# A change to a kernel

A Trainium2 kernel in raw Bass. Each change is traced through the code before it is run; then its result is given, and at the end why.

## The inputs

From the reference program:

~~~python
D_MODEL = 1024
BATCH = 1
SEQ = 1024
DEPTH = 1
CHUNK = 64
HEAD_DIM = 64
SB_HEADS = D_MODEL // 4 // HEAD_DIM
SB_WIDTH = SB_HEADS * HEAD_DIM
SB_BLOCK = 128
LRU_WIDTH = D_MODEL // 2
LRU_BLOCKS = 8
LRU_BLOCK_DIM = LRU_WIDTH // LRU_BLOCKS
LRU_C = 8.0
CONV_WIDTH = 4
SWA_HEADS = D_MODEL // 4 // HEAD_DIM
SWA_KV_HEADS = 2
SWA_GROUP = SWA_HEADS // SWA_KV_HEADS
SWA_WIDTH = SWA_HEADS * HEAD_DIM
SWA_KV_WIDTH = SWA_KV_HEADS * HEAD_DIM
WINDOW = 128
WINDOW_CHUNKS = WINDOW // CHUNK
REL_BUCKETS = 32
REL_MAX_DIST = 128
D_MIX = SB_WIDTH + LRU_WIDTH + SWA_WIDTH
D_IN = 3 * SB_WIDTH + 2 * LRU_WIDTH + SWA_WIDTH + 2 * SWA_KV_WIDTH
D_FF = 4 * D_MODEL
EPS = 1e-6
NEG_INF = -1e30
kernel_name = "hymba_style_sb_rglru_swa_encoder"
_drawn_inputs = setup_inputs
def setup_inputs(seed: int = 0) -> dict:
    key = jax.random.key(seed)
    ks = jax.random.split(key, 20)
    f32 = jnp.float32
    L = DEPTH
    def nrm(k, shape, scale):
        return jax.random.normal(k, shape, f32) * scale
    def gain(k, shape):
        return 1.0 + 0.05 * jax.random.normal(k, shape, f32)
    a0 = jax.random.uniform(ks[10], (L, LRU_WIDTH), f32, 0.9, 0.999)
    return {
        "x": jax.random.normal(ks[0], (BATCH, SEQ, D_MODEL), f32),
        "g_pre_mix": gain(ks[1], (L, D_MODEL)),
        "w_in": nrm(ks[2], (L, D_MODEL, D_IN), D_MODEL ** -0.5),
        "conv_w": nrm(ks[3], (L, CONV_WIDTH, LRU_WIDTH), CONV_WIDTH ** -0.5),
        "conv_b": nrm(ks[4], (L, LRU_WIDTH), 0.01),
        "lru_wa": nrm(ks[5], (L, LRU_BLOCKS, LRU_BLOCK_DIM, LRU_BLOCK_DIM), LRU_BLOCK_DIM ** -0.5),
        "lru_ba": nrm(ks[6], (L, LRU_WIDTH), 0.01),
        "lru_wx": nrm(ks[7], (L, LRU_BLOCKS, LRU_BLOCK_DIM, LRU_BLOCK_DIM), LRU_BLOCK_DIM ** -0.5),
        "lru_bx": nrm(ks[8], (L, LRU_WIDTH), 0.01),
        "lru_lambda": jnp.log(a0) - jnp.log1p(-a0),
        "swa_sinks": nrm(ks[9], (L, SWA_HEADS), 0.5),
        "rel_bias": nrm(ks[11], (REL_BUCKETS, SWA_HEADS), 0.5),
        "g_group": gain(ks[12], (L, D_MIX)),
        "w_out": nrm(ks[13], (L, D_MIX, D_MODEL), D_MIX ** -0.5),
        "g_post_mix": gain(ks[14], (L, D_MODEL)),
        "g_pre_mlp": gain(ks[15], (L, D_MODEL)),
        "w_ff_in": nrm(ks[16], (L, D_MODEL, D_FF), D_MODEL ** -0.5),
        "w_ff_out": nrm(ks[17], (L, D_FF, D_MODEL), D_FF ** -0.5),
        "g_post_mlp": gain(ks[18], (L, D_MODEL)),
    }
def setup_inputs(seed=0):
    import zlib
    import numpy as np
    out = dict(_drawn_inputs(seed))
    spreads = {}
    factors = {'lru_ba': 41.591, 'lru_bx': 29.392, 'swa_sinks': 200.0}
    for name, (base, spread) in spreads.items():
        noise = np.random.default_rng([zlib.crc32(name.encode()), seed]).standard_normal(out[name].shape)
        drawn = base * np.exp(spread * noise) if base else spread * noise
        out[name] = __import__('jax').numpy.asarray(drawn.astype(out[name].dtype))
    for name, factor in factors.items():
        out[name] = (out[name] * factor).astype(out[name].dtype)
    return out
~~~

## The kernel

This version passes the check below. Parts that the changes do not touch are left out, as marked.

~~~python
import math
from contextlib import ExitStack
import numpy as np
import concourse.bass as bass
from concourse import mybir
F32 = mybir.dt.float32
F32R = mybir.dt.float32r
U32 = mybir.dt.uint32
ALU = mybir.AluOpType
ACT = mybir.ActivationFunctionType
AX_X = mybir.AxisListType.X
P = 128
BANK = 512
S = 1024
D = 1024
HEAD = 64
CHUNK = 64
DFF = 4 * D
# ... lines 19 to 27 left out
TOK = S // P
# ... lines 29 to 36 left out
CHUNK_FF = 1024
STAGES = 2 * DFF // CHUNK_FF
PRODUCTS = 7
P1, P2, P6, P5, P7, P3, P4 = range(PRODUCTS)
FRESH = (P1, P2, P5)
A_SLOTS, B_SLOTS = 3, 4
COLUMNS = {"g_pre_mix": KD, "g_pre_mlp": KD, "g_group": KD, "conv_w": CONV_WIDTH * LRU_TILES,
# ... lines 44 to 54 left out
def encoder_layer(nc, x, w_in, lru_wa, lru_wx, swa_sinks, rel_bias, w_out, g_post_mix, w_ff_in,
# ... lines 56 to 58 left out
    with ExitStack() as ctx:
        K = 1024
        base = (nc.sbuf_base + 31) // 32 * 32
        ACT_AT, W_AT, STAGE_AT, Y_AT, X_AT, WORK_AT, CONST_AT = (
# ... lines 63 to 65 left out
        def at(name, shape, offset, dt=F32):
            return nc.alloc_sbuf_tensor_at(name, shape, dt, offset=offset)
# ... lines 68 to 71 left out
        def sem(name):
            return ctx.enter_context(nc.semaphore(name))
# ... lines 74 to 80 left out
        sb_r = (at("sb_r0", [P, S], ACT_AT + 32 * K), at("sb_r1", [P, S], ACT_AT + 36 * K),
                at("sb_r2", [P, S], X_AT + 32 * K))
        sb_mask = at("sb_mask", [P, S], X_AT + 36 * K)
# ... lines 84 to 90 left out
        ut = (at("ut0", [P, KD, BANK], X_AT + 16 * K), at("ut1", [P, KD, BANK], ACT_AT + 48 * K))
        h_back = (at("h_back0", [P, 4, D], X_AT + 16 * K), at("h_back1", [P, 4, D], ACT_AT + 48 * K))
        a_sum = at("a_sum", [P, 4, BANK], W_AT)
        junk_late = at("junk_late", [P, D], W_AT)
        b_op = at("b_op", [P, B_SLOTS, 2, 2, BANK], W_AT + 8 * K, F32R)
        a_op = at("a_op", [P, A_SLOTS, 2, 2, BANK], ACT_AT, F32R)
        wq21 = at("wq21", [P, 4, BANK], X_AT)
        wq12 = at("wq12", [P, 4, BANK], X_AT + 8 * K)
        wq22 = at("wq22", [P, 4, BANK], ACT_AT + 32 * K)
        w_sum = at("w_sum", [P, 4, BANK], ACT_AT + 40 * K)
        wq11 = at("wq11", [P, 4, BANK], X_AT + 32 * K)
        w_hi = at("w_hi", [P, 2, 2048], W_AT, F32R)
        w_lo = at("w_lo", [P, 2, 2048], W_AT + 16 * K, F32R)
        stage = at("stage", [P, 2, 1024], STAGE_AT)
        y = at("y", [P, TOK, D], Y_AT)
        xr = at("xr", [P, 10, S], X_AT)
        f_hi = at("f_hi", [P, OUT_K, S], X_AT, F32R)
# ... lines 108 to 114 stand in the diff
                      at("out_gained3", [P, 2, D], ACT_AT + 32 * K))
        work = at("work", [P, 6, S], WORK_AT)
        ident = const("ident", P)
        ones = const("ones", 1)
        rs_row = const("rs_row", S)
        bias_band = const("bias_band", 2 * P)
        columns_c = const("columns_c", sum(COLUMNS.values()))
        first = [sum(list(COLUMNS.values())[:i]) for i in range(len(COLUMNS))]
        g_pre_mix_c, g_pre_mlp_c, g_group_c, conv_w_c, conv_b_c, ba_c, bx_c, lam_c = (
            columns_c[:, at:at + width] for at, width in zip(first, COLUMNS.values()))
# ... lines 125 to 132 left out
        sumsq_b = const("sumsq_b", TOK)
# ... lines 134 to 148 left out
        ps = ctx.enter_context(nc.psum_tensor("ps", [P, 8, BANK], F32))
        wt_slots = (work[:, 4, :], work[:, 5, :], rs_row)
# ... lines 151 to 168 left out
        sumsq_ready, rs0_ready, rstd_ready = (
            sem("sumsq_ready"), sem("rs0_ready"), sem("rstd_ready"))
# ... lines 171 to 201 left out
        wq_loaded = [sem(f"wq_loaded{i}") for i in range(4)]
        a_hi_ready, a_lo_ready, b_hi_ready, b_lo_ready = (
            sem("a_hi_ready"), sem("a_lo_ready"), sem("b_hi_ready"), sem("b_lo_ready"))
        half_done, product_done = sem("half_done"), sem("product_done")
# ... lines 206 to 213 stand in the diff
        block = ctx.enter_context(nc.Block())
        def proj_bank(g, n, half):
            return 2 * n + half + (4 if g == 1 else 0)
        CQ, C_KV = 6, 7
# ... lines 218 to 229 left out
               work[:, 2, :], work[:, 3, :]]
        def w_slot(t, slot, kind):
            v = t[:, slot, :]
            return (v.rearrange("p (k n) -> p k n", k=KD) if kind == "in"
# ... lines 234 to 241 stand in the diff
            return 1 + max(GAINED.index((i, c)) for c in range(2))
        def gained_rows(i):
            return y_gained[(0, 1, 0, 2)[i // 2]][:, i % 2, :]
        def h_rows(i):
# ... lines 246 to 274 left out
        def slot_free(eng, g):
            if 2 <= g < N_IN + 2:
                eng.wait_ge(proj_ready, 4 * (g - 1))
            elif g >= N_IN + 2:
# ... lines 279 to 302 left out
            return WINDOW_ROWS + FILL_UNITS.index(u)
        def bank_out(n):
            return 7 if n < N_EARLY else 4 + (n - N_EARLY + 3) % 4
# ... lines 306 to 311 stand in the diff
            n, kk = divmod(half, 2)
            if kk:
                eng.wait_ge(product_done, 2 * n + 2)
            else:
                eng.wait_ge(half_done, n + 1)
        def act_reads(n):
            count = 0
            for s, i in (divmod(m, PRODUCTS) for m in range(n)):
                if i in (P1, P6, P5, P4) and (s % 2 == 0 or s == 1):
                    count += 2
            return count
        def dve_reads(n):
            count = 0
# ... lines 325 to 330 stand in the diff
            return 4 * (s // 2) + F_ORDER.index(name) + 1
        IN_SUMS = ("T2", "S2", "T3", "S3", "S4", "T4", "T1")
        SUMS = (IN_SUMS, ("T2", "S1", *IN_SUMS[1:]))
        LAST_SUMS = ("T2", "S1", "S2", "T3", "S3", "T4", "S4")
        def sum_count(s, name):
# ... lines 336 to 339 left out
            if s == 0 and name == "T2":
                return 2
            ahead = 2 + sum(len(SUMS[r % 2]) for r in range(s))
            return ahead + (SUMS[s % 2] if s < STAGES - 1 else LAST_SUMS).index(name) + 1
        @block.sync
        def _(sp):
            def half_granule(dst, src, piece, slot):
                if not (isinstance(piece, int) and piece < 2):
                    sp.wait_ge(w_lo_ready, piece - 1)
                sp.dma_start(dst, src).then_inc(stage_loaded[slot], 16)
# ... lines 350 to 422 left out
            sp.dma_start(rs_row[:, :], g_post_mix.partition_broadcast(P)).then_inc(rows_loaded, 16)
# ... lines 424 to 428 left out
            def block_of(s, i, j):
                at_chunk = CHUNK_FF * (s // 2)
                if s % 2:
                    rows, cols = at_chunk + BANK * i, BANK * j
                    w = w_ff_out[0]
                else:
                    rows, cols = BANK * i, at_chunk + BANK * j
                    w = w_ff_in[0]
                return w[rows:rows + BANK, cols:cols + BANK].rearrange("(k p) n -> p k n", p=P)
# ... lines 438 to 450 left out
            sp.dma_start(rs_row[:, :], g_post_mlp.partition_broadcast(P)).then_inc(rows_loaded, 16)
            for s in range(1, STAGES):
                sp.wait_ge(b_lo_ready, halves(s - 1, P7))
# ... lines 454 to 456 left out
                sp.wait_ge(b_lo_ready, halves(s - 1, P3))
                sp.dma_start(wq22[:, :, :], block_of(s, 1, 1)).then_inc(wq_loaded[3], 16)
                sp.wait_ge(b_lo_ready, halves(s - 1, P4))
                sp.dma_start(wq21[:, :, :], block_of(s, 1, 0)).then_inc(wq_loaded[2], 16)
            for i in range(TOK):
                sp.wait_ge(h_stored[i], 16)
            sp.wait_ge(a_lo_ready, halves(STAGES - 2, P4))
# ... lines 464 to 470 stand in the diff
                    sp.wait_ge(out_ready, FINAL.index(i) + 1)
                sp.dma_start(out[0, P * i:P * (i + 1), :], y[:, i, :]).then_inc(out_stored, 16)
            sp.wait_ge(out_stored, 16 * TOK)
        @block.gpsimd
        def _(pool):
# ... lines 476 to 480 left out
            after(nc.gpsimd.memset(ident[:, :], 0.0))
            nc.gpsimd.affine_select(out=ident[:, :], in_=ident[:, :], compare_op=ALU.not_equal,
# ... lines 483 to 492 left out
            for c in range(LRU_TILES):
# ... lines 494 to 499 left out
                after(nc.gpsimd.tensor_scalar(poly, poly, 0.044715, 1.0, ALU.mult, ALU.add))
                nc.gpsimd.tensor_tensor(poly, poly, g, ALU.mult).then_inc(gelu_poly, 1)
            def sum_squares(grp, tiles):
                pool.wait_ge(grp_sq, sum(len(x) for x in GROUPS[:grp + 1]))
                while len(tiles) > 1:
                    for a, b in zip(tiles[0::2], tiles[1::2]):
                        ins = nc.gpsimd.tensor_tensor(a, a, b, ALU.add)
# ... lines 507 to 530 left out
            for i in range(TOK - 1):
# ... lines 532 to 534 left out
                nc.gpsimd.tensor_tensor(gained_rows(i), y[:, i, :], rs_row[:, :],
                                        ALU.mult).then_inc(y_gain_done, 1)
        @block.tensor
        def _(pe):
            def three_passes(dst, stat, mov, first, last, chained=False):
                nc.tensor.matmul(dst, stat[0], mov[0], start=first, stop=False,
                                 skip_group_check=chained)
                nc.tensor.matmul(dst, stat[0], mov[1], start=False, stop=False,
                                 skip_group_check=chained)
                return nc.tensor.matmul(dst, stat[1], mov[0], start=False, stop=last,
                                        skip_group_check=chained)
            def first_granule(half):
                whi, wlo = w_slot(w_hi, 0, "in"), w_slot(w_lo, 0, "in")
                toks = slice(BANK * half, BANK * (half + 1))
                for k in range(KD):
# ... lines 550 to 552 left out
                    for n in range(2):
                        cols = slice(P * n, P * (n + 1))
                        mm = three_passes(ps[:, proj_bank(0, n, half), :],
                                          (whi[:, k, cols], wlo[:, k, cols]),
# ... lines 557 to 560 left out
            def feature_major(g, n, half):
                whi, wlo = w_slot(w_hi, g % 2, "in"), w_slot(w_lo, g % 2, "in")
                for k in range(KD):
                    cols = slice(P * n, P * (n + 1))
# ... lines 565 to 604 left out
            def group_sums(grp, bank, squares):
                pe.wait_ge(sq_summed, grp + 1)
                for i in range(TOK):
                    mm = nc.tensor.matmul(ps[:, bank, i:i + 1], squares[:, P * i:P * (i + 1)],
                                          ones[:, :], start=i == 0, stop=True,
                                          skip_group_check=True)
# ... lines 611 to 712 left out
            def scores(u):
# ... lines 714 to 721 left out
                for c in range(pieces(2 * u)):
                    cols = slice(BANK * c, min(BANK * (c + 1), keys(2 * u)))
# ... lines 724 to 805 left out
            def turn_hidden_inputs(ts):
                for t in ts:
# ... lines 808 to 811 left out
                    elif t < 8:
# ... lines 813 to 815 left out
                    for i in range(4):
                        mm = nc.tensor.transpose(ps[:, turned_bank(t), P * i:P * (i + 1)],
                                                 h_rows(4 * half + i)[:, P * k:P * (k + 1)],
                                                 ident[:, :])
                    mm.then_inc(xt_ready, 1)
            for e, (s, g) in enumerate(OUT_ORDER):
# ... lines 822 to 826 left out
                for i, k in enumerate((2, 0)):
# ... lines 828 to 830 left out
                    token_major((N_IN + g) % 2, act_hi, act_lo, s, (k, k + 1), bank_out(n + i),
                                first=k, last=k + 1).then_inc(y_ready, 1)
# ... lines 833 to 837 left out
            def half_product(s, n, kk, k, t, fresh):
                half = 2 * n + kk
                a, b = a_op[:, (half + 2) % A_SLOTS], b_op[:, (half + 3) % B_SLOTS]
                cols = slice(P * t, P * (t + 1))
                stat, mov = (a, b) if s % 2 else (b, a)
                return three_passes(ps[:, 4 * (n % 2) + t, :],
                                    (stat[:, 0, k, cols], stat[:, 1, k, cols]),
# ... lines 845 to 848 left out
            def product(s, i):
                n = PRODUCTS * s + i
                last = n == N_PRODUCTS - 1
                for kk in range(2):
                    pe.wait_ge(a_lo_ready, 2 * n + kk + 1)
                    pe.wait_ge(b_lo_ready, 2 * n + kk + 1)
                    if kk == 0 and n >= 2:
                        if act_reads(n - 1):
                            pe.wait_ge(act_evicted, act_reads(n - 1))
                        if dve_reads(n - 1):
                            pe.wait_ge(dve_evicted, dve_reads(n - 1))
                    elif n == 0 and kk == 0:
                        turns_off(pe, 3)
                    if last:
                        continue
                    for k in range(2):
                        for t in range(4):
                            if n == 0:
                                turn_hidden_inputs(TURNS_AT[kk].get(4 * k + t, ()))
                            elif n == 1 and kk == 0 and k == 0:
                                turn_off(pe, 2 * KD - 4 + t)
                            mm = half_product(s, n, kk, k, t, i in FRESH)
                            if kk == 1 and k == 1 and t % 2:
                                mm.then_inc(product_done, 1)
                    if kk == 0:
                        mm.then_inc(half_done, 1)
                if last:
                    for t in range(4):
# ... lines 877 to 879 left out
                        mm.then_inc(product_done, 1)
            for s in range(STAGES):
                for i in range(PRODUCTS):
# ... lines 883 to 901 stand in the diff
            n_step = [0]
            def after(ins):
                n_step[0] += 1
                ins.then_inc(act_step, 1)
                act.wait_ge(act_step, n_step[0])
            def round_weights(s, slot):
                nc.scalar.copy(w_hi[:, slot, 1024 * s:1024 * (s + 1)], stage[:, s, :])\
# ... lines 909 to 918 left out
            def squares(i, junk, rows=None):
                if n_squares[0]:
                    act.wait_ge(sumsq_ready, n_squares[0])
                n_squares[0] += 1
                nc.scalar.activation(junk, y[:, i, :] if rows is None else rows, ACT.Square,
                                     accum_out=sumsq[:, i:i + 1]).then_inc(sumsq_ready, 1)
            def first_rsqrt(cols, used):
                act.wait_ge(sumsq_ready, n_squares[0])
# ... lines 927 to 929 left out
                after(nc.scalar.activation(ln_var[:, cols], sumsq[:, cols], ACT.Ln,
                                           scale=1.0 / D, bias=eps_c[:, :]))
                nc.scalar.activation(rs0[:, cols], ln_var[:, cols], ACT.Exp, scale=-0.5)\
                    .then_inc(rs0_ready, 1)
            def spread_copy():
                act.wait_ge(rs_spread, 1)
                for half in range(2):
                    ins = nc.scalar.copy(rs_row[:, BANK * half:BANK * (half + 1)],
                                         ps[:, 5 + 2 * half, :])
                ins.then_inc(rs_row_ready, 1)
            def group_rsqrt(grp):
                cols = slice(TOK * grp, TOK * (grp + 1))
                act.wait_ge(grp_var, grp + 1)
                after(nc.scalar.activation(ln_var[:, cols], var[:, cols], ACT.Ln))
                nc.scalar.activation(rs0[:, cols], ln_var[:, cols], ACT.Exp, scale=-0.5)\
# ... lines 945 to 952 left out
            def round_quarter(q):
                s, odd = divmod(q, 2)
                act.wait_ge(stage_loaded[s] if odd else quarter_loaded[s], 16)
                nc.scalar.copy(w_hi[:, 0, BANK * q:BANK * (q + 1)],
# ... lines 957 to 969 left out
            nc.scalar.copy(rel_row, ps[0:4, 4, 0:REL_SPAN + 1]).then_inc(rel_copied, 1)
# ... lines 971 to 1035 left out
            def window_value_copies():
                act.wait_ge(cv_turned, 1)
                for b in range(2):
                    nc.scalar.copy(cvtok[:, 4 * b:4 * b + 4, :], ps[:, 4 + b, :]).then_inc(cv_copied, 1)
# ... lines 1040 to 1149 left out
            for n in range(2):
                nc.scalar.activation(work[:, 4 + n, :], o_t[n], ACT.Square).then_inc(grp_sq, 1)
# ... lines 1152 to 1174 left out
            def a_source(s, i, kk):
# ... lines 1176 to 1185 left out
                if i in (P1, P2, P4):
                    first = 4 * (i != P1) + 2 * kk
# ... lines 1188 to 1207 left out
            def round_a(n, kk):
                half = 2 * n + kk
                src = a_source(*divmod(n, PRODUCTS), kk)
                if half >= A_SLOTS:
                    half_read(act, half - A_SLOTS)
                nc.scalar.copy(a_op[:, (half + 2) % A_SLOTS, 0], src).then_inc(a_hi_ready, 1)
            def round_b(n, kk):
                half = 2 * n + kk
                src = b_source(*divmod(n, PRODUCTS), kk)
                if half >= B_SLOTS:
                    half_read(act, half - B_SLOTS)
                nc.scalar.copy(b_op[:, (half + 3) % B_SLOTS, 0], src).then_inc(b_hi_ready, 1)
# ... lines 1220 to 1223 left out
            def evict(n):
                s, i = divmod(n, PRODUCTS)
                if i not in (P1, P6, P5, P4) or s % 2 and s > 1:
                    return
                if s == 1 and i == P1:
                    for t in range(6, TOK):
                        act.wait_ge(h_stored[t], 16)
                if s % 2 == 0 and i == P1 and s:
                    act.wait_ge(a_lo_ready, halves(s - 1, P4))
                    act.wait_ge(sums_ready, sum_count(s - 1, "T1"))
                if s % 2 == 0 and i == P4:
                    act.wait_ge(a_lo_ready, halves(s, P7))
                for pair in range(2):
                    act.wait_ge(product_done, 2 * n + pair + 1)
                    ts = slice(2 * pair, 2 * pair + 2)
                    if s % 2:
                        first = 2 * pair + (0 if i in (P1, P6) else 4)
                        c = 0 if i in (P1, P4) else 1
                        dst = y[:, first:first + 2, BANK * c:BANK * (c + 1)]
                    else:
                        dst = {P1: f11, P6: f12, P5: f22, P4: f21}[i][:, ts, :]
                    b = 4 * (n % 2) + 2 * pair
                    if s % 2 == 0 and i == P4:
                        nc.scalar.activation(dst, ps[:, b:b + 2, :], ACT.Relu)\
                            .then_inc(act_evicted, 1)
                    else:
                        nc.scalar.copy(dst, ps[:, b:b + 2, :]).then_inc(act_evicted, 1)
                if s % 2 == 0 and i == P4:
                    act.wait_ge(act_evicted, act_reads(n + 1))
                    nc.scalar.activation(f21[:, :, :], f21[:, :, :], ACT.Square)\
                        .then_inc(f_ready, 1)
            n_relu = [0]
            def relu_squared(s, i):
                f = {P2: f11, P7: f22, P3: f12}[i]
                act.wait_ge(dve_evicted, dve_reads(PRODUCTS * s + i + 1))
# ... lines 1259 to 1261 left out
                nc.scalar.activation(f[:, :, :], f[:, :, :], ACT.Square).then_inc(f_ready, 1)
# ... lines 1263 to 1290 left out
            round_operands(1, [0])
            turned((12, 13, 14, 15))
            round_operands(1, [1])
            SQUARES_AT = {1: (6,), 2: (7,), 3: (0,), 4: (1,), 5: (2,), 6: (3,), 7: (4,), 8: (5,)}
# ... lines 1295 to 1303 stand in the diff
                if n:
                    evict(n - 1)
                    if n + 1 < N_PRODUCTS:
                        round_operands(n + 1)
                    for t in SQUARES_AT.get(n, ()):
                        scaled_squares(t)
                if s % 2 == 0 and i in (P6, P3, P4):
                    relu_squared(s, i - 1 if i != P6 else P2)
                if n == last + P7:
                    act.wait_ge(a_lo_ready, halves(STAGES - 1, P7))
                    act.wait_ge(dve_evicted, dve_reads(last + P2 + 1))
                    for i in range(4):
                        late_squares(i, 0, sumsq_b)
                if n == last + P3:
                    act.wait_ge(dve_evicted, dve_reads(last + P7 + 1))
                    for i in range(4, TOK):
# ... lines 1320 to 1327 stand in the diff
                after(nc.scalar.activation(ln_var[:, i:i + 1], sumsq[:, i:i + 1], ACT.Ln,
# ... lines 1329 to 1334 stand in the diff
                        nc.scalar.activation(rstd_diag[:, j, :], ident[:, :], ACT.Copy,
                                             scale=rstd[:, j:j + 1]).then_inc(diag_ready, 1)
            for i, bank in BY_TENSOR.items():
                act.wait_ge(sums_in_banks, i + 1)
                nc.scalar.copy(y[:, i, :], ps[:, bank:bank + 2, :].rearrange("p b n -> p (b n)"))\
                    .then_inc(out_by_act, 1)
        @block.vector
        def _(dve):
# ... lines 1343 to 1347 left out
            def rest_weights(g, s, slot):
                dve.wait_ge(w_hi_ready, 2 * g + s + 1)
                cols = slice(1024 * s, 1024 * (s + 1))
                nc.vector.tensor_tensor(w_lo[:, slot, cols], stage[:, s, :],
                                        w_hi[:, slot, cols].bitcast(F32), ALU.subtract)\
# ... lines 1353 to 1356 left out
            def newton(cols):
                v, r0, t, r = var[:, cols], rs0[:, cols], rs_t[:, cols], rstd[:, cols]
# ... lines 1359 to 1361 left out
                return nc.vector.scalar_tensor_tensor(out=r, in0=t, scalar=1.5, in1=r0,
                                                      op0=ALU.add, op1=ALU.mult)
            def rsqrt(cols, ready):
                dve.wait_ge(rs0_ready, ready)
                after(nc.vector.tensor_scalar(var[:, cols], sumsq[:, cols], 1.0 / D, EPS,
                                              ALU.mult, ALU.add))
                newton(cols).then_inc(rstd_ready, 1)
                dve.wait_ge(rstd_ready, ready)
            def group_variance(grp, bank):
                cols = slice(TOK * grp, TOK * (grp + 1))
                dve.wait_ge(grp_sum, grp + 1)
                nc.vector.tensor_scalar(var[:, cols], ps[:, bank, 0:TOK],
                                        1.0 / (P * len(GROUPS[grp])), EPS, ALU.mult, ALU.add)\
# ... lines 1375 to 1388 left out
            def rest_quarter(q):
                s, odd = divmod(q, 2)
                dve.wait_ge(w_hi_ready if odd else quarter_hi, s + 1)
                cols = slice(BANK * q, BANK * (q + 1))
                nc.vector.tensor_tensor(w_lo[:, 0, cols], stage[:, s, BANK * odd:BANK * (odd + 1)],
                                        w_hi[:, 0, cols].bitcast(F32), ALU.subtract)\
# ... lines 1395 to 1409 left out
            after(nc.vector.tensor_tensor(decay_c[:, :], decay_c[:, :], lam_t[:, :], ALU.add))
# ... lines 1411 to 1452 left out
            def copy_scaled(g, half, n):
                dve.wait_ge(proj_ready, 4 * g + 2 * half + n + 1)
                toks = slice(BANK * half, BANK * (half + 1))
                src = ps[:, proj_bank(g, n, half), :]
# ... lines 1457 to 1493 left out
            def window_max(h):
# ... lines 1495 to 1506 left out
                first = int(h < 2)
# ... lines 1508 to 1549 left out
            def backward(t, first, n):
                last = t[:, first + n - 1:first + n]
# ... lines 1552 to 1598 left out
            def mix_tiles(j):
# ... lines 1600 to 1603 left out
                for i in tiles:
# ... lines 1605 to 1608 left out
                    nc.vector.scalar_tensor_tensor(
                        out=y[:, i, :], in0=gained_rows(i), scalar=rstd[:, i:i + 1],
                        in1=x_again[:, i, :] if i < 4 else work[:, i - 4, :],
                        op0=ALU.mult, op1=ALU.add).then_inc(h_ready, 1)
# ... lines 1613 to 1617 left out
            def mix_rows(e):
                s, g = OUT_ORDER[e]
                cols = slice(BANK * (g % 2), BANK * (g % 2 + 1))
                for grp in (1, 2):
# ... lines 1622 to 1630 left out
                    nc.vector.scalar_tensor_tensor(
# ... lines 1632 to 1634 left out
                        op0=ALU.mult, op1=ALU.add).then_inc(y_added, 1)
# ... lines 1636 to 1642 left out
            def a_source(s, i, kk):
                ks = slice(2 * kk, 2 * kk + 2)
                if s % 2:
                    return {P1: f11, P2: f12, P6: f11, P5: f21, P7: a_sum, P3: f12,
                            P4: f22}[i][:, ks, :]
                if i in (P1, P2, P4):
                    first = 4 * (i != P1) + 2 * kk
                    return ut[int(i == P4)][:, first:first + 2, :]
                return {P6: a_sum, P5: ut[1], P7: f21, P3: a_sum}[i][:, ks, :]
# ... lines 1652 to 1658 left out
            def rest_b(n, kk):
                half = 2 * n + kk
                slot = b_op[:, (half + 3) % B_SLOTS]
                src = {P1: wq11, P2: wq21, P6: wq11, P5: w_sum, P7: wq12, P3: wq22,
                       P4: wq21}[n % PRODUCTS][:, 2 * kk:2 * kk + 2, :]
                dve.wait_ge(b_hi_ready, half + 1)
                nc.vector.tensor_tensor(slot[:, 1], src, slot[:, 0].bitcast(F32),
                                        ALU.subtract).then_inc(b_lo_ready, 1)
            def rest_operands(n, kks=range(2)):
                if n == N_PRODUCTS:
# ... lines 1669 to 1672 left out
            def block_sum(s, name):
                u11, u12, u21, u22 = ut[0][:, 0:4], ut[0][:, 4:8], ut[1][:, 0:4], ut[1][:, 4:8]
                if name[0] == "T":
                    out, a, b = {"T1": (w_sum, wq12, wq11), "T2": (wq11, wq22, w_sum),
                                 "T3": (wq12, wq22, wq12), "T4": (wq21, wq21, wq11)}[name]
                    for block in {"T1": (0, 1), "T2": (3,), "T3": (), "T4": ()}[name]:
                        dve.wait_ge(wq_loaded[block], 16 * (s + 1))
                    if name != "T1":
                        dve.wait_ge(sums_ready, sum_count(s, "T2" if name == "T4" else "T1"))
                elif s % 2:
                    out, a, b = {"S1": (f21, f21, f22), "S2": (f11, f21, f11),
                                 "S3": (a_sum, f22, f11), "S4": (f12, f12, f11)}[name]
                    if name == "S1":
                        dve.wait_ge(f_ready, f_count(s, "f21"))
                    else:
                        dve.wait_ge(sums_ready, sum_count(s, "S1" if name == "S2" else "S2"))
                else:
                    out, a, b = {"S1": (u21, u21, u22), "S2": (a_sum, u21, u11),
                                 "S3": (f21, u22, a_sum), "S4": (a_sum, u12, a_sum)}[name]
                    if name == "S1":
                        turns_off(dve, 2 * KD - 1)
                    else:
                        dve.wait_ge(sums_ready, 3 if name == "S2" else sum_count(s, "S2"))
                nc.vector.tensor_tensor(out[:, :, :], a[:, :, :], b[:, :, :],
                                        ALU.add if name == "S1" else ALU.subtract)\
                    .then_inc(sums_ready, 1)
            n_evicted = [0]
            def added(dst, bank):
                n_evicted[0] += 1
                nc.vector.tensor_tensor(dst, dst, ps[:, bank:bank + 2, :], ALU.add)\
                    .then_inc(dve_evicted, 1)
            def evict_hidden(n, s, i):
                if i not in (P2, P7, P3):
                    return
                f = {P2: f11, P7: f22, P3: f12}[i]
                copied = {P2: P1, P7: P5, P3: P6}[i]
                dve.wait_ge(act_evicted, act_reads(PRODUCTS * s + copied + 1))
                for pair in range(2):
                    dve.wait_ge(product_done, 2 * n + pair + 1)
                    added(f[:, 2 * pair:2 * pair + 2, :], 4 * (n % 2) + 2 * pair)
            def evict_output(n, s, i):
                half, c = {P1: (0, 0), P2: (0, 0), P6: (0, 1), P5: (1, 1), P7: (1, 1),
                           P3: (0, 1), P4: (1, 0)}[i]
                if s == 1:
                    if i in (P1, P6, P5, P4):
                        return
                    copied = {P2: P1, P7: P5, P3: P6}[i]
                    dve.wait_ge(act_evicted, act_reads(PRODUCTS * s + copied + 1))
                elif s == 3 and i == P4:
                    dve.wait_ge(act_evicted, act_reads(PRODUCTS * (s - 1)))
                dve.wait_ge(dve_evicted, n_evicted[0])
                for pair in range(2):
                    dve.wait_ge(product_done, 2 * n + pair + 1)
# ... lines 1726 to 1731 stand in the diff
                    evict_output(n, s, i)
                else:
                    evict_hidden(n, s, i)
            n_gained = [0]
            def gained_half(i, c):
# ... lines 1737 to 1743 stand in the diff
            mix_rows(0)
            for j in range(3):
                for e in range(4 * j + 1, 4 * j + 5):
                    mix_rows(e)
# ... lines 1748 to 1757 left out
            block_sum(0, "T1")
            turned((9, 11))
            rest_operands(1, [0])
            block_sum(0, "T2")
            rest_operands(1, [1])
# ... lines 1763 to 1768 stand in the diff
                    evict(n - 1)
                    rest_operands(n + 1, range(2) if i == P2 else [1])
                for name in (SUMS_AT if s < STAGES - 1 else LAST_SUMS_AT)[i]:
# ... lines 1772 to 1778 stand in the diff
                    dve.wait_ge(sumsq_ready, 3 * TOK)
                    after(nc.vector.scalar_tensor_tensor(out=e, in0=norm_x, scalar=EPS, in1=norm_x,
                                                         op0=ALU.mult, op1=ALU.mult))
                    after(nc.vector.scalar_tensor_tensor(out=e, in0=sumsq[:, :], scalar=1.0 / D,
                                                         in1=e, op0=ALU.mult, op1=ALU.add))
# ... lines 1784 to 1786 left out
                if s == STAGES - 1 and i in (P5, P7):
# ... lines 1788 to 1790 left out
                    dve.wait_ge(dve_evicted, dve_reads(PRODUCTS * s + P2 + 1))
                    for tile in ((0, 1) if i == P5 else (2, 3)):
                        gained_half(tile, 0)
            def final_tile(i):
                nc.vector.scalar_tensor_tensor(out=y[:, i, :], in0=out_gained[i // 2][:, i % 2, :],
                                               scalar=rstd[:, i:i + 1],
                                               in1=h_back[i // 4][:, i % 4, :],
                                               op0=ALU.mult, op1=ALU.add).then_inc(out_ready, 1)
            def final_rsqrt(tiles, count):
                cols = slice(tiles[0], tiles[-1] + 1)
                dve.wait_ge(sumsq_ready, 4 * TOK + tiles[-1] + 1)
                after(nc.vector.scalar_tensor_tensor(out=var[:, cols], in0=sumsq[:, cols],
                                                     scalar=1.0 / D, in1=var_b[:, cols],
                                                     op0=ALU.mult, op1=ALU.add))
# ... lines 1805 to 1822 stand in the diff
            dve.wait_ge(b_lo_ready, halves(STAGES - 1, P4))
            dve.wait_ge(sumsq_ready, 4 * TOK)
            dve.wait_ge(eps_row_ready, 1)
            nc.vector.scalar_tensor_tensor(out=var_b[:, :], in0=sumsq_b[:, :], scalar=1.0 / D,
# ... lines 1827 to 1854 stand in the diff
def laid_out(inputs):
    def in_tiles(name):
        v = np.asarray(inputs[name])[0].reshape(-1, P)
        if name == "g_group":
            last = v[-2:].reshape(2, 2, HEAD).transpose(1, 0, 2).reshape(2, P)
            v = np.concatenate([v[:-2], last])
# ... lines 1861 to 1880 left out
~~~

## The check

Each version is built for the chip and then run in the instruction-level simulator with its race detector on. The run must end, and the outputs must be finite and agree with the reference within bounds. A version can fail by a data race, a semaphore race, a deadlock, NaN or inf, wrong values, a read of memory that it has not written, or a refusal by the build. The simulator fills memory that was never written with NaN and refuses most reads of bytes that still belong to an earlier tile.

## Change 1, to the kernel above

~~~diff
--- before.py
+++ after.py
@@ -108,7 +108,7 @@
         f_lo = at("f_lo", [P, OUT_K, S], X_AT + 16 * K, F32R)
         y_gained = (at("y_gained0", [P, 2, D], STAGE_AT), at("y_gained1", [P, 2, D], X_AT + 8 * K),
                     at("y_gained2", [P, 2, D], ACT_AT + 24 * K))
-        rstd_diag = at("rstd_diag", [P, 2, P], X_AT)
+        rstd_diag = at("rstd_diag", [P, 3, P], X_AT)
         out_gained = (at("out_gained0", [P, 2, D], X_AT + 32 * K),
                       at("out_gained1", [P, 2, D], ACT_AT + 40 * K),
                       at("out_gained2", [P, 2, D], X_AT + 8 * K),
@@ -206,8 +206,8 @@
         act_evicted, dve_evicted = sem("act_evicted"), sem("dve_evicted")
         f_relu, f_ready, sums_ready = sem("f_relu"), sem("f_ready"), sem("sums_ready")
         var_b_ready, eps_row_ready = sem("var_b_ready"), sem("eps_row_ready")
-        diag_ready, sums_in_banks, out_by_act = (
-            sem("diag_ready"), sem("sums_in_banks"), sem("out_by_act"))
+        diag_ready, sums_in_banks, out_by_act, h_seeded = (
+            sem("diag_ready"), sem("sums_in_banks"), sem("out_by_act"), sem("h_seeded"))
         h_loaded, out_gain_done, out_ready, out_stored = (
             sem("h_loaded"), sem("out_gain_done"), sem("out_ready"), sem("out_stored"))
         act_step, dve_step, pool_step = sem("act_step"), sem("dve_step"), sem("pool_step")
@@ -234,8 +234,8 @@
                     else v.rearrange("p (k n) -> p k n", k=OUT_K))
         MIX_SETS = ((0, 1), (2, 3), (4, 5), (6, 7))
         N_ROOTS = 1 + len(MIX_SETS)
-        BY_TENSOR = {0: 0, 1: 2}
-        FINAL = (2, 3, 4, 5, 6, 7)
+        BY_TENSOR = {0: 0, 1: 2, 2: 4}
+        FINAL = (3, 4, 5, 6, 7)
         GAINED = ((0, 0), (1, 0), (2, 0), (3, 0), (4, 1), (5, 1), (6, 1), (7, 1),
                   (0, 1), (1, 1), (2, 1), (3, 1), (4, 0), (5, 0), (6, 0), (7, 0))
         def gains_of(i):
@@ -306,6 +306,7 @@
         def added_to(n):
             return n - N_EARLY
         N_PRODUCTS = PRODUCTS * STAGES
+        LAST_BANKS = 4 * ((N_PRODUCTS - 1) % 2)
         def halves(s, i):
             return 2 * (PRODUCTS * s + i) + 2
         def half_read(eng, half):
@@ -325,6 +326,10 @@
             for s, i in (divmod(m, PRODUCTS) for m in range(n)):
                 if i in (P2, P3, P7) or s % 2 and s > 1:
                     count += 2
+                if s == STAGES - 1 and i == P7:
+                    count += 2
+                if s == STAGES - 1 and i == P4:
+                    count -= 2
             return count
         F_ORDER = ("f11", "f22", "f12", "f21")
         def f_count(s, name):
@@ -464,7 +469,7 @@
             for half in range(2):
                 sp.dma_start(h_back[half][:, :, :], h_dram[BANK * half:BANK * (half + 1), :]
                              .rearrange("(i p) d -> p i d", p=P)).then_inc(h_loaded, 16)
-            for i in (2, 3, 0, 4, 5, 1, 6, 7):
+            for i in (3, 0, 4, 1, 5, 6, 2, 7):
                 if i in BY_TENSOR:
                     sp.wait_ge(out_by_act, i + 1)
                 else:
@@ -883,19 +888,14 @@
                     if s == 0 and i == P2:
                         turn_hidden_inputs((14, 15))
                     product(s, i)
-            pe.wait_ge(h_loaded, 32)
-            pe.wait_ge(dve_evicted, dve_reads(N_PRODUCTS - 1))
             for i, bank in BY_TENSOR.items():
-                for c in range(2):
-                    nc.tensor.matmul(ps[:, bank + c, :], ident[:, :],
-                                     h_back[0][:, i, BANK * c:BANK * (c + 1)],
-                                     start=True, stop=False)
+                pe.wait_ge(h_seeded, i + 1)
                 pe.wait_ge(diag_ready, i + 1)
                 pe.wait_ge(out_gain_done, gains_of(i))
                 for c in range(2):
                     mm = nc.tensor.matmul(ps[:, bank + c, :], rstd_diag[:, i, :],
-                                          out_gained[0][:, i, BANK * c:BANK * (c + 1)],
-                                          start=False, stop=True)
+                                          out_gained[i // 2][:, i % 2, BANK * c:BANK * (c + 1)],
+                                          start=False, stop=True, skip_group_check=True)
                 mm.then_inc(sums_in_banks, 1)
         @block.scalar
         def _(act):
@@ -1295,9 +1295,13 @@
             def late_squares(i, c, total):
                 n_squares[0] += 1
                 act.wait_ge(sumsq_ready, n_squares[0] - 1)
-                nc.scalar.activation(junk_late[:, BANK * c:BANK * (c + 1)],
-                                     y[:, i, BANK * c:BANK * (c + 1)], ACT.Square,
+                src = (y[:, i, BANK * c:BANK * (c + 1)] if total is sumsq_b or i < 4
+                       else ps[:, LAST_BANKS + i - 4, :])
+                nc.scalar.activation(junk_late[:, BANK * c:BANK * (c + 1)], src, ACT.Square,
                                      accum_out=total[:, i:i + 1]).then_inc(sumsq_ready, 1)
+            def seed(i, bank):
+                nc.scalar.copy(ps[:, bank:bank + 2, :].rearrange("p b n -> p (b n)"),
+                               h_back[0][:, i, :]).then_inc(h_seeded, 1)
             last = PRODUCTS * (STAGES - 1)
             for n in range(N_PRODUCTS):
                 s, i = divmod(n, PRODUCTS)
@@ -1320,8 +1324,10 @@
                         late_squares(i, 1, sumsq_b)
             act.wait_ge(sumsq_ready, n_squares[0])
             for i in range(TOK):
-                act.wait_ge(dve_evicted, dve_reads(last + P3) + i // 2 + 1 if i < 4
-                            else dve_reads(last + P3 + 1) + i - 3)
+                if i < 4:
+                    act.wait_ge(dve_evicted, dve_reads(last + P3) + i // 2 + 1)
+                else:
+                    act.wait_ge(product_done, 2 * (N_PRODUCTS - 1) + i - 3)
                 late_squares(i, 1 - i // 4, sumsq)
                 act.wait_ge(var_b_ready, 1)
                 act.wait_ge(sumsq_ready, n_squares[0])
@@ -1329,6 +1335,14 @@
                                            scale=1.0 / D, bias=var_b[:, i:i + 1]))
                 nc.scalar.activation(rs0[:, i:i + 1], ln_var[:, i:i + 1], ACT.Exp, scale=-0.5)\
                     .then_inc(rs0_ready, 1)
+                if i == 3:
+                    act.wait_ge(h_loaded, 32)
+                    act.wait_ge(dve_evicted, dve_reads(N_PRODUCTS - 1))
+                    seed(0, BY_TENSOR[0])
+                    seed(1, BY_TENSOR[1])
+                if i == 6:
+                    act.wait_ge(out_gain_done, gains_of(5))
+                    seed(2, BY_TENSOR[2])
                 if i == 5:
                     act.wait_ge(rstd_ready, N_ROOTS + 1)
                     for j in BY_TENSOR:
@@ -1726,6 +1740,11 @@
                     first = 4 * half + 2 * pair
                     added(y[:, first:first + 2, BANK * c:BANK * (c + 1)],
                           4 * (n % 2) + 2 * pair)
+                    if s == STAGES - 1 and i == P7:
+                        n_evicted[0] += 1
+                        banks = ps[:, LAST_BANKS + 2 * pair:LAST_BANKS + 2 * pair + 2, :]
+                        nc.vector.tensor_tensor(banks, banks, y[:, first:first + 2, 0:BANK],
+                                                ALU.add).then_inc(dve_evicted, 1)
             def evict(n):
                 s, i = divmod(n, PRODUCTS)
                 if s % 2:
@@ -1737,7 +1756,11 @@
                 assert GAINED[n_gained[0]] == (i, c)
                 n_gained[0] += 1
                 cols = slice(BANK * c, BANK * (c + 1))
-                nc.vector.tensor_tensor(out_gained[i // 2][:, i % 2, cols], y[:, i, cols], rs_row[:, cols],
+                src = y[:, i, cols]
+                if i >= 4 and c == 0:
+                    dve.wait_ge(product_done, 2 * (N_PRODUCTS - 1) + i - 3)
+                    src = ps[:, LAST_BANKS + i - 4, :]
+                nc.vector.tensor_tensor(out_gained[i // 2][:, i % 2, cols], src, rs_row[:, cols],
                                         ALU.mult).then_inc(out_gain_done, 1)
             SUMS_AT = (("T2", "S1", "S2"), ("T3",), ("S3",), ("S4",), ("T4",), (), ("T1",))
             LAST_SUMS_AT = (("T2", "S1", "S2"), ("T3",), ("S3", "T4"), ("S4",), (), (), ())
@@ -1763,6 +1786,9 @@
             block_sum(0, "S1")
             for n in range(N_PRODUCTS):
                 s, i = divmod(n, PRODUCTS)
+                if s % 2 and i == P1:
+                    block_sum(s, "T2")
+                    block_sum(s, "S1")
                 if n:
                     if i != P2:
                         rest_operands(n + 1, [0])
@@ -1772,7 +1798,7 @@
                     if name == "T1":
                         if s + 1 < STAGES:
                             block_sum(s + 1, name)
-                    elif s % 2 or name != "S1" and (s or name != "T2"):
+                    elif name != "S1" and (s and s % 2 == 0 or name != "T2"):
                         block_sum(s, name)
                 if n == 2 * PRODUCTS - 1:
                     e = var[:, 0:TOK]
@@ -1805,18 +1831,6 @@
                 dve.wait_ge(rs0_ready, N_ROOTS + 1 + tiles[-1])
                 newton(cols).then_inc(rstd_ready, 1)
                 dve.wait_ge(rstd_ready, N_ROOTS + count)
-            last_sum = {}
-            def last_tile_sum(t):
-                n = N_PRODUCTS - 1
-                dve.wait_ge(product_done, 2 * n + t + 1)
-                n_evicted[0] += 1
-                nc.vector.tensor_tensor(y[:, 4 + t, 0:BANK], y[:, 4 + t, 0:BANK],
-                                        ps[:, 4 * (n % 2) + t, :], ALU.add)\
-                    .then_inc(dve_evicted, 1)
-                last_sum[4 + t] = n_evicted[0]
-            def summed_gained(i):
-                dve.wait_ge(dve_evicted, last_sum[i])
-                gained_half(i, 0)
             def final(i):
                 dve.wait_ge(out_gain_done, gains_of(i))
                 final_tile(i)
@@ -1827,28 +1841,20 @@
                                            in1=eps_row, op0=ALU.mult, op1=ALU.add)\
                 .then_inc(var_b_ready, 1)
             dve.wait_ge(dve_evicted, n_evicted[0])
-            gained_half(4, 1)
-            gained_half(5, 1)
-            last_tile_sum(0)
-            gained_half(6, 1)
-            gained_half(7, 1)
-            last_tile_sum(1)
+            for i in range(4, TOK):
+                gained_half(i, 1)
             for i in range(4):
                 gained_half(i, 1)
             dve.wait_ge(h_loaded, 32)
             dve.wait_ge(var_b_ready, 1)
             final_rsqrt(range(4), 1)
-            last_tile_sum(2)
-            final(2)
-            last_tile_sum(3)
+            gained_half(4, 0)
+            gained_half(5, 0)
             final(3)
-            summed_gained(4)
-            summed_gained(5)
+            gained_half(6, 0)
+            gained_half(7, 0)
             final_rsqrt((4, 5, 6, 7), 2)
-            final(4)
-            final(5)
-            for i in (6, 7):
-                summed_gained(i)
+            for i in range(4, TOK):
                 final(i)
 INPUTS = ["x", "w_in", "lru_wa", "lru_wx", "swa_sinks", "rel_bias", "w_out", "g_post_mix", "w_ff_in",
           "w_ff_out", "g_post_mlp"]
~~~

### Trace

1. Hunks in order.
- `rstd_diag` grows from 2 to 3 slots of 512 bytes at `X_AT`.
- Semaphore `h_seeded` is added.
- `BY_TENSOR` gains tile 2 on banks 4,5, and `FINAL` loses tile 2.
- `LAST_BANKS` = 4*(27%2) = 4.
- `dve_reads` counts +2 for the last stage's P7 and 0 for its P4.
- The output DMA order changes.
- PE loses the identity matmuls and two waits, and gains a wait on `h_seeded`.
- ACT squares tiles 4-7 from banks 4-7 and seeds banks 0-5 with h.
- DVE adds y into banks 4-7 at P7, and `gained_half` reads those banks.
- T2 and S1 of odd stages move to the top of the iteration.
- `last_tile_sum` and `summed_gained` go, and the tail is reordered.

2. `rstd_diag` ends at `X_AT`+1536, inside old `wq21`. The last readers of `wq21` are the roundings for P4. ACT writes the diagonals after `rstd_ready`, which DVE raises after `dve.wait_ge(b_lo_ready, halves(STAGES - 1, P4))`. That closes the overwrite.

3. What do banks 4-7 hold after n=25 (P7)? `FRESH` is P1, P2, P5, so P6, P7 and P4 continue on the same-parity banks: n=21, 23, 25, 27 all use 4-7. After P7 the banks hold P1+P6+P7, and P4 adds to that. The removed code added bank 4+t to `y[:, 4+t, 0:BANK]`. The new code adds that y half into the bank before P4, so the sum is the same.

4. Operands of the new add: `banks` is [P,2,512] fp32 in PSUM, and y is [P,2,512] in SBUF. There is one PSUM input and the output is 4-byte, both legal. For pair 0 the banks are 4,5 with y tiles 4,5; for pair 1 they are 6,7 with tiles 6,7. `added` first reads the bank for the c=1 half, and the next instruction, on the same engine, reads that bank and overwrites it in place. The first writes only y c=1 and the second reads y c=0, so no value passes between them.

5. Is y c=0 of tiles 4-7 ready for DVE? ACT wrote it at n=13. The old wait for it stood only under `s == 3 and i == P4`. In stage 2, `evict_hidden` waits for `act_reads(14 + P1 + 1)`, which counts n=13, and DVE passes there long before n=25.

6. Does P4 add rather than overwrite? The Trainium skill's PSUM page states that only TensorE changes the written bits, and that VectorE and ScalarE writes leave them. P1 wrote all 512 columns of all partitions, so the bits are set and a `start=False` matmul accumulates on DVE's value. P4 carries `fresh` False. The line that forms the start flag is left out; P4 already needed the carried sum before the change.

7. Counts: evict(25) now raises `dve_evicted` 4 times. `dve_reads(26)` includes the 2+2, and PE waits for it before n=27, so both bank adds precede P4. `dve_reads(last + P3)` is dve_reads(26), and i<4 adds 1,1,2,2, matching P3's two increments. `dve_reads(28)` subtracts P4's pair, which no one issues now. PE at n=26 needs only dve_reads(25), so no cycle forms.

8. `product_done` before n=27 is 54, and the last product raises it once per t. ACT for i=4..7 waits 55..58 and reads banks 4..7. `1 - i // 4` gives c=0, and `total` is `sumsq`, so the PSUM source is chosen. The early `sumsq_b` calls for tiles 4-7 still read y c=1, after dve_reads(26).

9. Gain order: `GAINED` lists (0..3,0), (4..7,1), (0..3,1), (4..7,0). The calls are two pairs in the loop, then `range(4, TOK)` c=1, then 0-3 c=1, then 4,5,6,7 c=0. Every assert holds. `gained_half(4,0)` waits 55 and reads bank 4.

10. Do ACT and DVE meet on bank 4? ACT's Square of tile 4 and DVE's `gained_half(4, 0)` both wait only for 55, with nothing between them; banks 5-7 are the same. Both are reads, so the values are not in doubt in memory order. The PSUM page warns that two engines reading one bank × quadrant at once raise a collision on silicon and can return wrong data. This is a real hardware hazard. Whether the race detector reports two reads cannot be told from the printed lines.

11. Seeds 0 and 1 come after `dve_reads(27)`, the last reader of banks 0-3, and after `h_loaded` 32. P3 was the last PE writer, and PE is on banks 4-7. The bits in banks 0-3 are set by fresh P5 and then P3, so the diagonal matmul adds to h.

12. Seed 2 overwrites banks 4,5. ACT's own squares of tiles 4 and 5 completed, since each later one waits `sumsq_ready`. DVE's reads: `gains_of(5)` = 1+13 = 14, reached after `gained_half(5, 0)`. PE's t=0,1 are done at 56, and i=6 waited 57. All three parties are ordered.

13. PE tail: the removed `h_loaded` and `dve_evicted` waits now stand before the seeds, and `h_seeded` 1,2,3 carries them. Tile 2 reads `out_gained[1][:, 0]`, and `gains_of(2)` = 11 covers both halves. `diag_ready` reaches 3 at i=5, since the loop runs over `BY_TENSOR`, and rstd 0-3 are ready.

14. Can ACT and DVE block each other? ACT i=5 needs the first final root, which needs ACT i=0..3 only. ACT i=6 needs gain 14, which DVE gives after that root and `product_done` 56. DVE's second root needs ACT i=7, and ACT waits on nothing later than gain 14. There is no cycle.

15. Outputs: DVE finishes 3,4,5,6,7, which equals `FINAL`. ACT copies 0,1,2 after `sums_in_banks` 1,2,3. For y tile 2, DVE's last read is gain 11, which PE waited for. SP's order 3,0,4,1,5,6,2,7 only delays DMAs.

16. Moved sums, n=7: T2 writes `wq11` from `wq22` and `w_sum`. ACT's reads of `wq11` for P1 finished: `rest_operands(7)` ran at n=6 and waited for ACT's `b_hi_ready`; DVE's own reads are covered by T2's wait for `sums_ready` at T1's count, which DVE raises after them. T1 of stage 1 ran at n=6, and `wq22` is loaded after b_lo of n=5. n=8 uses `f12` and `wq21`, neither touched.

17. S1 now waits for f21 (`f_ready` 4) before DVE prepares n=8. ACT raises it in `evict(6)`, before `round_operands(8)`, and needs product 6, whose operands DVE finished at n=5. Stage 3 behaves alike with f_ready 8 at n=21. The order T2, S1, S2 matches `sum_count`. The new filter skips T2 and S1 once for odd stages, keeps T2 for stage 2, and leaves stage 0 to the pre-loop calls. No sum is lost or doubled.

18. Weighing: no unordered write, miscount or cycle is found. The riskiest new write is seed 2 over banks 4,5, closed by `act.wait_ge(out_gain_done, gains_of(5))`. The open doubt is the paired reads of step 10, which would show as a bank conflict if reads against reads are reported. The forecast is a pass, with B as the alternative.

Verdict before the run: it passes the check (chance of passing: 77 in 100).

### Result

The version failed with a data race.

~~~text
PsumBankConflict: PSUM bank conflict (core 0): DVE READ(ps) and the earlier Activation READ(ps) both use PSUM bank 4, partitions 0-31, and nothing orders them: the earlier instruction is Activation instruction #655 and engine DVE is only synchronized with Activation instructions through #652.
Prior Instruction I-7282 : ACT Activation wait:S[sumsq_ready]>=36 out=[dt.float32@junk_late_72_set:[[1024, 128], [1, 512]], dt.float32@sumsq_105_set+4:[[8, 128], [1, 1]]] in=[dt.float32@ps_set+2048:[[4096, 128], [1, 512]], 0, 1, 0] func=ActivationFunctionType.Square  update:S[sumsq_ready]++1
Current Instruction I-8851 : DVE TensorTensor wait:S[product_done]>=111 out=[dt.float32@out_gained2_93_set:[[2048, 128], [1, 512]]] in=[dt.float32@ps_set+2048:[[4096, 128], [1, 512]], dt.float32@rs_row_98_set:[[1024, 128], [1, 512]]] op=AluOpType.mult  update:S[out_gain_done]++1
~~~

## Trying a fix

Step 10 found this fault: bank 4 is read by ACT's Square of tile 4 (instruction #655, which waits `sumsq_ready` 36) and by DVE's `gained_half(4, 0)`, which waits only `product_done` 111. DVE is synchronized through #652 only. Banks 5-7 repeat it, so each gain needs its own tile's square, `4 * TOK + i + 1`.

~~~diff
--- before.py
+++ after.py
@@ -1760,4 +1760,5 @@
                 if i >= 4 and c == 0:
                     dve.wait_ge(product_done, 2 * (N_PRODUCTS - 1) + i - 3)
+                    dve.wait_ge(sumsq_ready, 4 * TOK + i + 1)
                     src = ps[:, LAST_BANKS + i - 4, :]
                 nc.vector.tensor_tensor(out_gained[i // 2][:, i % 2, cols], src, rs_row[:, cols],
~~~

Tiles 4-7 wait for 37, 38, 39 and 40, so every DVE read of banks 4-7 follows ACT's read. No cycle forms: squares 4 and 5 need no gain of these tiles, square 6 needs the first root, already done, and square 7 follows seed 2, which needs gain 14 from tile 5. Later increments are ordered behind the counted ones. The remaining risk is a hidden fault in the seeded banks or the final matmuls, which this run had not reached. Chance of passing: 88 in 100.

The patched version passed the check.

The run confirms that the waits for 37 to 40 order the four pairs; no chip ran the patched version. It is a cure and keeps every part of the change, giving up the overlap of the two reads of one bank. The forecast's "which this run had not reached" fails for seeds 0 and 1: they stand at `i == 3`, ahead of the Square of tile 4. Other hunks were not tested alone.

## Why change 1 failed

The deciding rule is the Trainium skill's on its PSUM page: ScalarE and VectorE must not be on one bank × quadrant at once, two reads included. The page measured such overlapping reads raising `PSUM_COLLISION`, mostly with wrong data. A chip is harmed when the reads overlap, which the shared release at `product_done` makes possible (not run).

Before the change only `last_tile_sum` read the last product's banks, and Activation squared `y` after `dve_evicted`.

The trace in hindsight. Step 10 found the exact pair but left the consequence open: "Whether the race detector reports two reads cannot be told from the printed lines". The check counts a PSUM bank conflict as a data race, reads against reads included. Two waits on the same `product_done` value, with nothing between the readers, were enough to forecast a failure. Step 18 then weighed it as a mere doubt.

The trace also took `STAGES` as 4. It is 2 * 4096 // 1024 = 8, so `N_PRODUCTS` is 56, the last product is 55, the last P7 is 53, and the waits are 111 to 114, not 55 to 58. `LAST_BANKS` is still 4, because 55 is odd like 27. The last-stage product numbers in steps 3, 5, 7, 8 and 11 are therefore each 28 too low; their arguments hold with the right numbers, apart from that of step 5.

Step 5 relied on Activation's write at n=13. By the last P7, DVE itself had rewritten those `y` halves at n=27 and n=41, and `dve.wait_ge(dve_evicted, n_evicted[0])` orders them. What step 17 says of stage 3 holds; stages 5 and 7, which it leaves out, wait for `f_ready` 12 and 16. Step 12's values 56 and 57 are 112 and 113.

To carry over. When a change makes ScalarE and VectorE both access one PSUM bank × quadrant, reads included, check that a semaphore orders the two accesses; a shared wait on the tensor engine orders neither against the other.
